# A change to a kernel

A Trainium2 kernel in Tile for eight cores. Each change is traced through the code before it is run; then its result is given, and at the end why.

## The inputs

From the reference program:

~~~python
D_MODEL = 1024
BATCH = 1
SEQ = 256
DEPTH = 2
N_EVEN = (DEPTH + 1) // 2
N_ODD = DEPTH // 2
HEAD_DIM = 64
N_HEADS = D_MODEL // HEAD_DIM
N_KV_HEADS = 4
GROUP = N_HEADS // N_KV_HEADS
Q_WIDTH = N_HEADS * HEAD_DIM
KV_WIDTH = N_KV_HEADS * HEAD_DIM
QKV_WIDTH = Q_WIDTH + 2 * KV_WIDTH
WINDOW = 128
BLOCK = 128
NEG_INF = -1e30
POOL_WINDOWS = (2, 4, 8, 16)
N_POOL_GROUPS = len(POOL_WINDOWS)
POOL_GROUP_DIM = D_MODEL // N_POOL_GROUPS
D_FF = 2816
N_EXPERTS = 8
TOP_K = 2
D_FF_EXPERT = 3584
RMS_EPS = 1e-5
kernel_name = "hybrid_swa_sink_alibi_pool_moe_trunk"
_drawn_inputs = setup_float32
def setup_float32(seed: int = 0) -> dict:
    key = jax.random.key(0)
    ks = jax.random.split(key, 24)
    f32 = jnp.float32
    nrm = lambda k, shape, scale: jax.random.normal(k, shape, f32) * scale
    gain = lambda k, shape: 1.0 + 0.05 * jax.random.normal(k, shape, f32)
    return {
        "x": jax.random.normal(ks[0], (BATCH, SEQ, D_MODEL), f32),
        "attn_norm": gain(ks[1], (N_EVEN, D_MODEL)),
        "attn_w_qkv": nrm(ks[2], (N_EVEN, D_MODEL, QKV_WIDTH), D_MODEL ** -0.5),
        "attn_sinks": nrm(ks[3], (N_EVEN, N_HEADS), 0.5),
        "attn_w_o": nrm(ks[4], (N_EVEN, Q_WIDTH, D_MODEL), Q_WIDTH ** -0.5),
        "ffn_norm": gain(ks[5], (N_EVEN, D_MODEL)),
        "ffn_w_gate": nrm(ks[6], (N_EVEN, D_MODEL, D_FF), D_MODEL ** -0.5),
        "ffn_w_up": nrm(ks[7], (N_EVEN, D_MODEL, D_FF), D_MODEL ** -0.5),
        "ffn_w_down": nrm(ks[8], (N_EVEN, D_FF, D_MODEL), D_FF ** -0.5),
        "pool_norm": gain(ks[9], (N_ODD, D_MODEL)),
        "pool_w": nrm(ks[10], (N_ODD, N_POOL_GROUPS, POOL_GROUP_DIM, POOL_GROUP_DIM), POOL_GROUP_DIM ** -0.5),
        "pool_scale": gain(ks[11], (N_ODD, D_MODEL)),
        "moe_norm": gain(ks[12], (N_ODD, D_MODEL)),
        "moe_w_router": nrm(ks[13], (N_ODD, D_MODEL, N_EXPERTS), D_MODEL ** -0.5),
        "moe_w_gate": nrm(ks[14], (N_ODD, N_EXPERTS, D_MODEL, D_FF_EXPERT), D_MODEL ** -0.5),
        "moe_w_up": nrm(ks[15], (N_ODD, N_EXPERTS, D_MODEL, D_FF_EXPERT), D_MODEL ** -0.5),
        "moe_w_down": nrm(ks[16], (N_ODD, N_EXPERTS, D_FF_EXPERT, D_MODEL), D_FF_EXPERT ** -0.5),
        "final_norm": gain(ks[17], (D_MODEL,)),
    }
def setup_float32(seed=0):
    import zlib
    import numpy as np
    out = dict(_drawn_inputs(seed))
    spreads = {}
    factors = {}
    for name, (base, spread) in spreads.items():
        noise = np.random.default_rng([zlib.crc32(name.encode()), seed]).standard_normal(out[name].shape)
        drawn = base * np.exp(spread * noise) if base else spread * noise
        out[name] = __import__('jax').numpy.asarray(drawn.astype(out[name].dtype))
    for name, factor in factors.items():
        out[name] = (out[name] * factor).astype(out[name].dtype)
    return out
def setup_inputs():
    return {k: jnp.asarray(v).astype(jnp.bfloat16) for k, v in setup_float32(0).items()}
~~~

## The kernel

This version passes the check below.

~~~python
import numpy as np
import ml_dtypes
from concourse import mybir
import concourse.bass as bass
A3 = ("core_a", "core_b", "hbm")
G8 = [list(range(8))]
BF = mybir.dt.bfloat16
F32 = mybir.dt.float32
AF = mybir.ActivationFunctionType
OP = mybir.AluOpType
EPS = 1e-5
C = 128
def input_shard_spec():
    return {
        "attn_sinks": (None, A3),
        "attn_w_o": (None, None, A3),
        "ffn_w_gate": (None, None, A3),
        "ffn_w_up": (None, None, A3),
        "ffn_w_down": (None, A3, None),
        "moe_w_gate": (None, A3, None, None),
        "moe_w_up": (None, A3, None, None),
        "moe_w_down": (None, A3, None, None),
    }
def _tables():
    q = np.arange(128)[:, None]
    key = np.arange(256)[None, :]
    dist = np.zeros((128, 2, 256), np.float32)
    for b in range(2):
        d = b * 128 + q - key
        dist[:, b, :] = np.where((d >= 0) & (d < 128), d, 1e33)
    slopes = np.exp2(-8.0 * np.arange(1, 17) / 16).astype(np.float32)
    core = np.zeros((8, 128, 2 + 8 + 256), np.float32)
    for r in range(8):
        core[r, :, 0:2] = -slopes[2 * r : 2 * r + 2]
        core[r, :, 2 + r] = 1.0
        tok = np.arange(32) + 32 * r
        for k in range(8):
            w = (2, 4, 8, 16)[k // 2]
            core[r, :, 10 + k * 32 : 10 + (k + 1) * 32] = 1.0 / np.minimum(tok + 1, w)
    bf = np.zeros((128, 3, 128), np.float32)
    bf[:, 0, :] = np.eye(128)
    bf[:, 1, :] = np.triu(np.ones((128, 128)), 1)
    bf[:, 2, :] = np.arange(128)[None, :]
    return dist.reshape(128, 512), core, bf.astype(ml_dtypes.bfloat16)
def kernel(tc, ins, outs):
    nc = tc.nc
    pid = nc.sync.partition_id()
    t_dist, t_core, t_bf = _tables()
    d_dist = nc.inline_tensor(t_dist, name="t_dist")
    d_core = nc.inline_tensor(t_core, name="t_core")
    d_bf = nc.inline_tensor(t_bf, name="t_bf")
    seq = []
    def exchange(dst, src, **kw):
        seq.append(0)
        with tc.collective(replica_groups=G8, shared_outs=[dst], sems=1, stream=f"e{len(seq)}") as cc:
            (r,) = cc.sems
            inc = cc.remote_dma_broadcast_einops(dst, src, remote_sem=r, **kw)
            cc.wait_inc(r, inc, acquire=[dst])
    with tc.sbuf_pool(name="keep", bufs=1) as kp, tc.psum_pool(name="ps", bufs=1) as pp:
        wg = kp.tile([128, 8, 3584], BF, name="wg")
        wu = kp.tile([128, 8, 3584], BF, name="wu")
        cbf = kp.tile([128, 3, 128], BF, name="cbf")
        core = kp.tile([128, 266], F32, name="core")
        gain = kp.tile([128, 48], F32, name="gain")
        eps = kp.tile([128, 1], F32, name="eps")
        onesb = kp.tile([128, 128], BF, name="onesb")
        x3T = kp.tile([128, 8, 32], F32, name="x3T")
        ident = cbf[:, 0, :]
        def ps(tag, shape, dt, name):
            return pp.tile(shape, dt, tag=tag, name=name)
        with tc.sbuf_pool(name="front", bufs=1) as fp:
            x_sb = fp.tile([128, 2, 1024], BF, name="x_sb", tag="T1")
            xv = ins["x"][0, :, :].rearrange("(t p) f -> p t f", p=128)
            for t in range(2):
                nc.sync.dma_start(out=x_sb[:, t, :], in_=xv[:, t, :])
            nc.gpsimd.dma_start(out=cbf[:], in_=d_bf[:, :, :])
            wqkv = fp.tile([128, 8, 320], BF, name="wqkv", tag="W6")
            wv_ = ins["attn_w_qkv"][0, :, :].rearrange("(k p) c -> p k c", p=128)
            nc.sync.dma_start(out=wqkv[:, :, 0:128], in_=wv_[:, :, bass.ds(pid * 128, 128)])
            kcol = (pid // 2) * 64
            nc.sync.dma_start(out=wqkv[:, :, 128:192], in_=wv_[:, :, bass.ds(kcol + 1024, 64)])
            nc.sync.dma_start(out=wqkv[:, :, 256:320], in_=wv_[:, :, bass.ds(kcol + 1280, 64)])
            g_raw = fp.tile([48, 128], BF, name="g_raw")
            for i, n in enumerate(["attn_norm", "ffn_norm", "pool_norm", "pool_scale", "moe_norm", "final_norm"]):
                src = ins[n][:] if n == "final_norm" else ins[n][0, :]
                nc.scalar.dma_start(out=g_raw[8 * i : 8 * i + 8, :], in_=src.rearrange("(k p) -> k p", p=128))
            nc.sync.dma_start(out=core[:], in_=d_core[bass.ds(pid, 1), :, :].rearrange("o p c -> (o p) c"))
            dist = fp.tile([128, 512], F32, name="dist")
            nc.gpsimd.dma_start(out=dist[:], in_=d_dist[:, :])
            xo = fp.tile([128, 2, 128], BF, name="xo")
            nc.sync.dma_start(out=xo[:], in_=xv[:, :, bass.ds(pid * 128, 128)])
            sink = fp.tile([128, 2], BF, name="sink")
            nc.gpsimd.dma_start(out=sink[:], in_=ins["attn_sinks"][0:1, :].partition_broadcast(128).rearrange("p o c -> p (o c)") if False else ins["attn_sinks"][0, :].partition_broadcast(128))
            wo = fp.tile([128, 8, 128], BF, name="wo")
            nc.sync.dma_start(out=wo[:], in_=ins["attn_w_o"][0, :, :].rearrange("(k p) c -> p k c", p=128))
            fg = fp.tile([128, 8, 352], BF, name="fg")
            fu = fp.tile([128, 8, 352], BF, name="fu")
            fd = fp.tile([128, 3, 1024], BF, name="fd")
            nc.sync.dma_start(out=fg[:], in_=ins["ffn_w_gate"][0, :, :].rearrange("(k p) c -> p k c", p=128))
            nc.sync.dma_start(out=fu[:], in_=ins["ffn_w_up"][0, :, :].rearrange("(k p) c -> p k c", p=128))
            nc.sync.dma_start(out=fd[:, 0:2, :], in_=ins["ffn_w_down"][0, 0:256, :].rearrange("(k p) c -> p k c", p=128))
            nc.sync.dma_start(out=fd[0:96, 2, :], in_=ins["ffn_w_down"][0, 256:352, :])
            wp = fp.tile([128, 4, 2, 256], BF, name="wp")
            nc.sync.dma_start(out=wp[:], in_=ins["pool_w"][0, :, :, :].rearrange("g (c p) d -> p g c d", p=128))
            wr = fp.tile([128, 8, 8], BF, name="wr")
            nc.gpsimd.dma_start(out=wr[:], in_=ins["moe_w_router"][0, :, :].rearrange("(k p) e -> p k e", p=128))
            mg = ins["moe_w_gate"][0, 0, :, :].rearrange("(k p) c -> p k c", p=128)
            mu = ins["moe_w_up"][0, 0, :, :].rearrange("(k p) c -> p k c", p=128)
            for j in range(7):
                for w, m_ in ((wg, mg), (wu, mu)):
                    for k in range(8):
                        nc.sync.dma_start(out=w[:, k, j * 512 : (j + 1) * 512], in_=m_[:, k, j * 512 : (j + 1) * 512])
            nc.vector.memset(eps[:], EPS)
            nc.vector.memset(onesb[:], 1.0)
            gp = ps("a", [128, 48], BF, "gp")
            nc.tensor.transpose(gp[:], g_raw[:], cbf[0:48, 0, 0:48])
            nc.vector.tensor_copy(out=gain[:], in_=gp[:])
            ssq = fp.tile([128, 2], F32, name="ssq")
            junk = fp.tile([128, 1024], BF, name="junk", tag="u0")
            junk2 = fp.tile([128, 1024], BF, name="junk2", tag="u1")
            nc.scalar.activation(out=junk[:], in_=x_sb[:, 0, :], func=AF.Square, accum_out=ssq[:, 0:1])
            nc.vector.scalar_tensor_tensor(out=junk2[:], in0=x_sb[:, 1, :], scalar=1.0, in1=x_sb[:, 1, :], op0=OP.mult, op1=OP.mult, accum_out=ssq[:, 1:2])
            rs = fp.tile([128, 2], F32, name="rs")
            nc.scalar.activation(out=rs[:], in_=ssq[:], func=AF.Sqrt, scale=1.0 / 1024, bias=eps[:])
            nc.vector.reciprocal(out=rs[:], in_=rs[:])
            xn = fp.tile([128, 2, 1024], BF, name="xn", tag="T2")
            xnT = fp.tile([128, 8, 256], BF, name="xnT", tag="T3")
            for t in range(2):
                nc.vector.tensor_scalar(out=xn[:, t, :], in0=x_sb[:, t, :], scalar1=rs[:, t : t + 1], scalar2=None, op0=OP.mult)
                xp = ps("bc"[t], [128, 8, 128], BF, f"xp{t}")
                for k in range(8):
                    nc.tensor.transpose(xp[:, k, :], xn[:, t, k * 128 : (k + 1) * 128], ident)
                nc.vector.tensor_tensor(out=xnT[:, :, t * 128 : (t + 1) * 128], in0=xp[:], in1=gain[:, 0:8].unsqueeze(2).to_broadcast([128, 8, 128]), op=OP.mult)
            xop = ps("d", [128, 2, 128], BF, "xop")
            for t in range(2):
                nc.tensor.transpose(xop[:, t, :], xo[:, t, :], ident)
            xoT = fp.tile([128, 256], F32, name="xoT")
            nc.scalar.copy(out=xoT[:], in_=xop[:].rearrange("p t c -> p (t c)"))
            nc.vector.tensor_copy(out=wqkv[:, :, 192:256], in_=wqkv[:, :, 128:192])
            qp = ps("e", [128, 256], F32, "qp")
            kpp = ps("f", [128, 256], F32, "kpp")
            vp = ps("g", [128, 2, 64], F32, "vp")
            for k in range(8):
                nc.tensor.matmul(qp[:], lhsT=wqkv[:, k, 0:128], rhs=xnT[:, k, :], start=(k == 0), stop=(k == 7))
            for k in range(8):
                nc.tensor.matmul(kpp[:], lhsT=wqkv[:, k, 128:256], rhs=xnT[:, k, :], start=(k == 0), stop=(k == 7))
            for t in range(2):
                for k in range(8):
                    nc.tensor.matmul(vp[:, t, :], lhsT=xnT[:, k, t * 128 : (t + 1) * 128], rhs=wqkv[:, k, 256:320], start=(k == 0), stop=(k == 7))
            qT = fp.tile([128, 256], BF, name="qT")
            kT = fp.tile([128, 256], BF, name="kT")
            v = fp.tile([128, 2, 64], BF, name="v")
            nc.scalar.activation(out=qT[:], in_=qp[:], func=AF.Copy, scale=0.125)
            nc.vector.tensor_copy(out=kT[:], in_=kpp[:])
            nc.scalar.copy(out=v[:], in_=vp[:])
            sk = fp.tile([128, 2], F32, name="sk")
            nc.vector.tensor_copy(out=sk[:], in_=sink[:])
            m = fp.tile([128, 2, 2], F32, name="m")
            den = fp.tile([128, 2, 2], F32, name="den")
            sd = fp.tile([128, 2, 2], F32, name="sd")
            oT = fp.tile([128, 256], BF, name="oT")
            for hh in range(2):
                lo = 64 * hh
                sp = ps("ab"[hh], [128, 2, 256], F32, f"sp{hh}")
                for b in range(2):
                    nc.tensor.matmul(sp[:, b, :], lhsT=qT[lo : lo + 64, b * 128 : (b + 1) * 128], rhs=kT[lo : lo + 64, :], start=True, stop=True)
                sb = fp.tile([128, 2, 256], F32, name=f"sb{hh}", tag=f"u{hh}")
                nc.vector.scalar_tensor_tensor(out=sb[:].rearrange("p b k -> p (b k)"), in0=dist[:], scalar=core[:, hh : hh + 1], in1=sp[:].rearrange("p b k -> p (b k)"), op0=OP.mult, op1=OP.add)
                nc.vector.tensor_reduce(out=m[:, hh, :], in_=sb[:], axis=mybir.AxisListType.X, op=OP.max)
                nc.vector.tensor_scalar(out=m[:, hh, :], in0=m[:, hh, :], scalar1=sk[:, hh : hh + 1], scalar2=-1.0, op0=OP.max, op1=OP.mult)
                p = fp.tile([128, 2, 256], F32, name=f"p{hh}")
                for b in range(2):
                    nc.scalar.activation(out=p[:, b, :], in_=sb[:, b, :], func=AF.Exp, bias=m[:, hh, b : b + 1], accum_out=den[:, hh, b : b + 1])
                    nc.scalar.activation(out=sd[:, hh, b : b + 1], in_=sk[:, hh : hh + 1], func=AF.Exp, bias=m[:, hh, b : b + 1])
                nc.vector.tensor_tensor(out=den[:, hh, :], in0=den[:, hh, :], in1=sd[:, hh, :], op=OP.add)
                nc.vector.reciprocal(out=den[:, hh, :], in_=den[:, hh, :])
                pb = fp.tile([128, 2, 256], BF, name=f"pb{hh}")
                nc.vector.tensor_tensor(out=pb[:], in0=p[:], in1=den[:, hh, :].unsqueeze(2).to_broadcast([128, 2, 256]), op=OP.mult)
                ptp = ps("cd"[hh], [128, 3, 128], BF, f"ptp{hh}")
                for i, (b, kt) in enumerate([(0, 0), (1, 0), (1, 1)]):
                    nc.tensor.transpose(ptp[:, i, :], pb[:, b, kt * 128 : (kt + 1) * 128], ident)
                pT = fp.tile([128, 3, 128], BF, name=f"pT{hh}")
                nc.vector.tensor_copy(out=pT[:], in_=ptp[:])
                op_ = ps("ef"[hh], [128, 256], F32, f"op{hh}")
                nc.tensor.matmul(op_[lo : lo + 64, 0:128], lhsT=v[:, 0, :], rhs=pT[:, 0, :], start=True, stop=True)
                nc.tensor.matmul(op_[lo : lo + 64, 128:256], lhsT=v[:, 0, :], rhs=pT[:, 1, :], start=True, stop=False)
                nc.tensor.matmul(op_[lo : lo + 64, 128:256], lhsT=v[:, 1, :], rhs=pT[:, 2, :], start=False, stop=True)
                nc.scalar.copy(out=oT[lo : lo + 64, :], in_=op_[lo : lo + 64, :])
            oA = fp.tile([128, 8, 256], BF, name="oA", tag="T1")
            exchange(oA[:], oT[:], repeat="R p f -> S p R f")
            for w in (fg, fu):
                for k in range(8):
                    nc.scalar.activation(out=w[:, k, :], in_=w[:, k, :], func=AF.Copy, scale=gain[:, 8 + k : 9 + k])
            for g in range(4):
                for c in range(2):
                    nc.scalar.activation(out=wp[:, g, c, :], in_=wp[:, g, c, :], func=AF.Copy, scale=gain[:, 16 + 2 * g + c : 17 + 2 * g + c])
            x1p = ps("g", [128, 256], F32, "x1p")
            for r in range(8):
                nc.tensor.matmul(x1p[:], lhsT=wo[:, r, :], rhs=oA[:, r, :], start=(r == 0), stop=(r == 7))
            x1s = fp.tile([128, 256], BF, name="x1s")
            nc.vector.tensor_tensor(out=x1s[:], in0=x1p[:], in1=xoT[:], op=OP.add)
            x1A = fp.tile([128, 8, 256], BF, name="x1A", tag="T2")
            exchange(x1A[:], x1s[:], repeat="R p f -> S p R f")
            sq = fp.tile([128, 8, 256], BF, name="sq", tag="T3")
            nc.vector.tensor_tensor(out=sq[:], in0=x1A[:], in1=x1A[:], op=OP.mult)
            msp = ps("h", [128, 256], F32, "msp")
            gps, ups = [], []
            MS = (128, 128, 96)
            for c in range(3):
                gpt = ps("abc"[c], [128, 256], F32, f"gpt{c}")
                upt = ps("def"[c], [128, 256], F32, f"upt{c}")
                for k in range(8):
                    nc.tensor.matmul(gpt[: MS[c], :], lhsT=fg[:, k, c * 128 : c * 128 + MS[c]], rhs=x1A[:, k, :], start=(k == 0), stop=(k == 7))
                for k in range(8):
                    nc.tensor.matmul(upt[: MS[c], :], lhsT=fu[:, k, c * 128 : c * 128 + MS[c]], rhs=x1A[:, k, :], start=(k == 0), stop=(k == 7))
                if c == 0:
                    for k in range(8):
                        nc.tensor.matmul(msp[:], lhsT=onesb[:], rhs=sq[:, k, :], start=(k == 0), stop=(k == 7))
                gps.append(gpt)
                ups.append(upt)
            rsb = fp.tile([128, 256], F32, name="rsb")
            nc.scalar.activation(out=rsb[:], in_=msp[:], func=AF.Sqrt, scale=1.0 / 1024, bias=eps[:])
            nc.vector.reciprocal(out=rsb[:], in_=rsb[:])
            aT = fp.tile([128, 3, 256], BF, name="aT")
            for c in range(3):
                M = MS[c]
                gs = fp.tile([128, 256], F32, name=f"gs{c}", tag=f"gs{c%2}")
                us = fp.tile([128, 256], F32, name=f"us{c}", tag=f"us{c%2}")
                nc.vector.tensor_tensor(out=gs[:M], in0=gps[c][:M], in1=rsb[:M], op=OP.mult)
                nc.scalar.activation(out=gs[:M], in_=gs[:M], func=AF.Silu)
                nc.vector.tensor_tensor(out=us[:M], in0=ups[c][:M], in1=rsb[:M], op=OP.mult)
                nc.vector.tensor_tensor(out=aT[:M, c, :], in0=gs[:M], in1=us[:M], op=OP.mult)
            ident8 = fp.tile([128, 128], BF, name="ident8")
            nc.vector.tensor_scalar(out=ident8[:], in0=ident, scalar1=0.125, scalar2=None, op0=OP.mult)
            snd = fp.tile([128, 8, 8, 48], BF, name="snd")
            nc.vector.memset(snd[:, 0, :, 0:16], 0.0)
            for kk in range(4):
                dp = ps("gabc"[kk], [128, 2, 256], F32, f"dp{kk}")
                for j in range(2):
                    k = 2 * kk + j
                    nc.tensor.matmul(dp[:, j, :], lhsT=ident8[:], rhs=x1A[:, k, :], start=True, stop=False)
                    for c in range(3):
                        nc.tensor.matmul(dp[:, j, :], lhsT=fd[: MS[c], c, k * 128 : (k + 1) * 128], rhs=aT[: MS[c], c, :], start=False, stop=(c == 2))
                    dst = snd[:, :, k, 16:48]
                    src = dp[:, j, :].rearrange("p (s t) -> p s t", s=8)
                    if j == 0:
                        nc.vector.tensor_copy(out=dst, in_=src)
                    else:
                        nc.scalar.copy(out=dst, in_=src)
                nc.vector.tensor_copy(out=snd[:, 1:8, 2 * kk : 2 * kk + 2, 0:16], in_=snd[:, 0:7, 2 * kk : 2 * kk + 2, 32:48])
            rcv = fp.tile([128, 8, 384], BF, name="rcv", tag="W6")
            exchange(rcv[:], snd[:].rearrange("p s k t -> p s (k t)"), rearrange="R p S f -> S p R f")
            x2p = ps("d", [128, 8, 48], F32, "x2p")
            for r in range(8):
                nc.tensor.matmul(x2p[:].rearrange("p k t -> p (k t)"), lhsT=ident, rhs=rcv[:, r, :], start=(r == 0), stop=(r == 7))
            x2 = fp.tile([128, 8, 48], F32, name="x2")
            nc.vector.tensor_copy(out=x2[:], in_=x2p[:])
            sq2 = fp.tile([128, 8, 48], BF, name="sq2")
            nc.scalar.activation(out=sq2[:], in_=x2p[:], func=AF.Square)
            ms2 = ps("e", [128, 48], F32, "ms2")
            for k in range(8):
                nc.tensor.matmul(ms2[:], lhsT=onesb[:], rhs=sq2[:, k, :], start=(k == 0), stop=(k == 7))
            rs2 = fp.tile([128, 48], F32, name="rs2")
            nc.scalar.activation(out=rs2[:], in_=ms2[:], func=AF.Sqrt, scale=1.0 / 1024, bias=eps[:])
            nc.vector.reciprocal(out=rs2[:], in_=rs2[:])
            h2 = fp.tile([128, 8, 48], F32, name="h2")
            nc.vector.tensor_tensor(out=h2[:], in0=x2[:], in1=rs2[:].unsqueeze(1).to_broadcast([128, 8, 48]), op=OP.mult)
            sw = fp.tile([128, 8, 32], F32, name="sw")
            s2 = fp.tile([128, 8, 48], F32, name="s2")
            s4 = fp.tile([128, 8, 48], F32, name="s4")
            s8 = fp.tile([128, 8, 48], F32, name="s8")
            def add(out, a, b):
                nc.vector.tensor_tensor(out=out, in0=a, in1=b, op=OP.add)
            add(sw[:, 0:2, :], h2[:, 0:2, 16:48], h2[:, 0:2, 15:47])
            add(s2[:, 2:8, 1:48], h2[:, 2:8, 1:48], h2[:, 2:8, 0:47])
            add(sw[:, 2:4, :], s2[:, 2:4, 16:48], s2[:, 2:4, 14:46])
            add(s4[:, 4:8, 3:48], s2[:, 4:8, 3:48], s2[:, 4:8, 1:46])
            add(sw[:, 4:6, :], s4[:, 4:6, 16:48], s4[:, 4:6, 12:44])
            add(s8[:, 6:8, 7:48], s4[:, 6:8, 7:48], s4[:, 6:8, 3:44])
            add(sw[:, 6:8, :], s8[:, 6:8, 16:48], s8[:, 6:8, 8:40])
            nc.vector.tensor_tensor(out=sw[:], in0=sw[:], in1=core[:, 10:266].rearrange("p (k t) -> p k t", k=8), op=OP.mult)
            pT2 = fp.tile([128, 8, 32], BF, name="pT2")
            nc.vector.tensor_tensor(out=pT2[:], in0=sw[:], in1=h2[:, :, 16:48], op=OP.subtract)
            yp = ps("f", [128, 8, 32], F32, "yp")
            for g in range(4):
                for j in range(2):
                    for c in range(2):
                        nc.tensor.matmul(yp[:, 2 * g + j, :], lhsT=wp[:, g, c, j * 128 : (j + 1) * 128], rhs=pT2[:, 2 * g + c, :], start=(c == 0), stop=(c == 1))
            nc.vector.tensor_tensor(out=x3T[:], in0=yp[:], in1=gain[:, 24:32].unsqueeze(2).to_broadcast([128, 8, 32]), op=OP.mult)
            nc.vector.tensor_tensor(out=x3T[:], in0=x3T[:], in1=x2[:, :, 16:48], op=OP.add)
            sq3 = fp.tile([128, 8, 32], BF, name="sq3")
            nc.scalar.activation(out=sq3[:], in_=x3T[:], func=AF.Square)
            ms3 = ps("g", [128, 32], F32, "ms3")
            for k in range(8):
                nc.tensor.matmul(ms3[:], lhsT=onesb[:], rhs=sq3[:, k, :], start=(k == 0), stop=(k == 7))
            rs3 = fp.tile([128, 32], F32, name="rs3")
            nc.scalar.activation(out=rs3[:], in_=ms3[:], func=AF.Sqrt, scale=1.0 / 1024, bias=eps[:])
            nc.vector.reciprocal(out=rs3[:], in_=rs3[:])
            h3 = fp.tile([128, 8, 32], F32, name="h3")
            nc.vector.tensor_tensor(out=h3[:], in0=x3T[:], in1=rs3[:].unsqueeze(1).to_broadcast([128, 8, 32]), op=OP.mult)
            nc.vector.tensor_tensor(out=h3[:], in0=h3[:], in1=gain[:, 32:40].unsqueeze(2).to_broadcast([128, 8, 32]), op=OP.mult)
            h3b = fp.tile([128, 8, 32], BF, name="h3b")
            nc.scalar.copy(out=h3b[:], in_=h3[:])
            wrf = fp.tile([128, 8, 8], F32, name="wrf")
            nc.vector.tensor_copy(out=wrf[:], in_=wr[:])
            lgp = ps("h", [16, 2, 8], F32, "lgp")
            for b in range(2):
                for k in range(8):
                    nc.tensor.matmul(lgp[:, b, :], lhsT=h3[:, k, b * 16 : (b + 1) * 16], rhs=wrf[:, k, :], start=(k == 0), stop=(k == 7))
            lg = fp.tile([16, 2, 8], F32, name="lg")
            nc.vector.tensor_copy(out=lg[:], in_=lgp[:])
            m8 = fp.tile([16, 2, 8], F32, name="m8")
            ex = fp.tile([16, 2, 8], F32, name="ex")
            dsum = fp.tile([16, 2], F32, name="dsum")
            snd2 = fp.tile([16, 2, 1032], BF, name="snd2", tag="T1")
            for b in range(2):
                nc.vector.max(out=m8[:, b, :], in_=lg[:, b, :])
            nc.vector.tensor_tensor(out=ex[:], in0=lg[:], in1=m8[:, :, 0:1].to_broadcast([16, 2, 8]), op=OP.subtract)
            nc.scalar.activation(out=ex[:], in_=ex[:], func=AF.Exp)
            for b in range(2):
                nc.vector.scalar_tensor_tensor(out=ex[:, b, :], in0=lg[:, b, :], scalar=m8[:, b, 1:2], in1=ex[:, b, :], op0=OP.is_ge, op1=OP.mult, accum_out=dsum[:, b : b + 1])
            nc.vector.reciprocal(out=dsum[:], in_=dsum[:])
            nc.vector.tensor_tensor(out=snd2[:, :, 1024:1032], in0=ex[:], in1=dsum[:].unsqueeze(2).to_broadcast([16, 2, 8]), op=OP.mult)
            for b in range(2):
                tp = ps("ab"[b], [16, 8, 128], BF, f"tp{b}")
                for k in range(8):
                    nc.tensor.transpose(tp[:, k, :], h3b[:, k, b * 16 : (b + 1) * 16], ident)
                if b == 0:
                    nc.vector.tensor_copy(out=snd2[:, b, 0:1024], in_=tp[:].rearrange("p k f -> p (k f)"))
                else:
                    nc.scalar.copy(out=snd2[:, b, 0:1024], in_=tp[:].rearrange("p k f -> p (k f)"))
            hA = kp.tile([128, 2, 1032], BF, name="hA")
            exchange(hA[:], snd2[:], repeat="R p b f -> S (R p) b f")
        with tc.sbuf_pool(name="late", bufs=1, reuse_waits="tile") as lp:
            wdt = [lp.tile([128, 8 if i < 3 else 4, 1024], BF, name=f"wd{i}", tag=f"wd{i}") for i in range(4)]
            md = ins["moe_w_down"][0, 0, :, :].rearrange("(k p) c -> p k c", p=128)
            for f in range(28):
                for h in range(2):
                    nc.sync.dma_start(out=wdt[f // 8][:, f % 8, h * 512 : (h + 1) * 512], in_=md[:, f, h * 512 : (h + 1) * 512])
            iota = cbf[:, 2, :]
            tmp = lp.tile([128, 2, 8], F32, name="tmp")
            ce = lp.tile([128, 2], F32, name="ce")
            nc.vector.tensor_tensor(out=tmp[:], in0=hA[:, :, 1024:1032], in1=core[:, 2:10].unsqueeze(1).to_broadcast([128, 2, 8]), op=OP.mult)
            nc.vector.tensor_reduce(out=ce[:], in_=tmp[:], axis=mybir.AxisListType.X, op=OP.add)
            mask = lp.tile([128, 2], F32, name="mask")
            maskb = lp.tile([128, 2], BF, name="maskb")
            nc.vector.tensor_scalar(out=mask[:], in0=ce[:], scalar1=0.0, scalar2=None, op0=OP.is_gt)
            nc.vector.tensor_copy(out=maskb[:], in_=mask[:])
            pos = ps("c", [128, 2], F32, "pos")
            nc.tensor.matmul(pos[:, 0:1], lhsT=cbf[:, 1, :], rhs=maskb[:, 0:1], start=True, stop=True)
            nc.tensor.matmul(pos[:, 1:2], lhsT=cbf[:, 1, :], rhs=maskb[:, 1:2], start=True, stop=False)
            nc.tensor.matmul(pos[:, 1:2], lhsT=onesb[:], rhs=maskb[:, 0:1], start=False, stop=True)
            poss = lp.tile([128, 2], F32, name="poss")
            nc.vector.tensor_copy(out=poss[:], in_=pos[:])
            S = lp.tile([128, 2, C], BF, name="S")
            SW = lp.tile([128, 2, C], BF, name="SW")
            for b in range(2):
                nc.vector.tensor_scalar(out=S[:, b, :], in0=iota[:, 0:C], scalar1=poss[:, b : b + 1], scalar2=mask[:, b : b + 1], op0=OP.is_equal, op1=OP.mult)
            for b in range(2):
                nc.vector.tensor_scalar(out=SW[:, b, :], in0=iota[:, 0:C], scalar1=poss[:, b : b + 1], scalar2=ce[:, b : b + 1], op0=OP.is_equal, op1=OP.mult)
            hT = lp.tile([128, 8, C], BF, name="hT")
            for i in range(2):
                hp = ps("de"[i], [128, 4, C], F32, f"hp{i}")
                for j in range(4):
                    k = 4 * i + j
                    for b in range(2):
                        nc.tensor.matmul(hp[:, j, :], lhsT=hA[:, b, k * 128 : (k + 1) * 128], rhs=S[:, b, :], start=(b == 0), stop=(b == 1))
                if i == 0:
                    nc.vector.tensor_copy(out=hT[:, 0:4, :], in_=hp[:])
                else:
                    nc.scalar.copy(out=hT[:, 4:8, :], in_=hp[:])
            stp = ps("f", [C, 2, 128], BF, "stp")
            for b in range(2):
                nc.tensor.transpose(stp[:, b, :], SW[:, b, :], ident)
            St = lp.tile([C, 8, 2, 16], BF, name="St")
            nc.vector.tensor_copy(out=St[:].rearrange("p s b t -> p b s t"), in_=stp[:].rearrange("p b (s t) -> p b s t", s=8))
            aE = lp.tile([128, 28, C], BF, name="aE")
            for j in range(7):
                gq = ps("gh"[j % 2], [128, 4, C], F32, f"gq{j}")
                uq = ps("ab"[j % 2], [128, 4, C], F32, f"uq{j}")
                for w, o in ((wg, gq), (wu, uq)):
                    for i in range(4):
                        f = 4 * j + i
                        for k in range(8):
                            nc.tensor.matmul(o[:, i, :], lhsT=w[:, k, f * 128 : (f + 1) * 128], rhs=hT[:, k, :], start=(k == 0), stop=(k == 7))
                sil = lp.tile([128, 4, C], F32, name=f"sil{j}", tag=f"sil{j%2}")
                nc.scalar.activation(out=sil[:], in_=gq[:], func=AF.Silu)
                nc.vector.tensor_tensor(out=aE[:, 4 * j : 4 * j + 4, :], in0=sil[:], in1=uq[:], op=OP.mult)
            yps = [ps("cd"[n], [C, 512], F32, f"yps{n}") for n in range(2)]
            for n in range(2):
                for f in range(28):
                    nc.tensor.matmul(yps[n][:], lhsT=aE[:, f, :], rhs=wdt[f // 8][:, f % 8, n * 512 : (n + 1) * 512], start=(f == 0), stop=(f == 27))
            y = lp.tile([C, 1024], BF, name="y")
            nc.vector.tensor_copy(out=y[:, 0:512], in_=yps[0][:])
            nc.scalar.copy(out=y[:, 512:1024], in_=yps[1][:])
            snd3 = lp.tile([128, 8, 8, 32], BF, name="snd3")
            Stf = St[:].rearrange("p s b t -> p (s b t)")
            for kk in range(4):
                zp = ps("efgh"[kk], [128, 2, 256], F32, f"zp{kk}")
                for j in range(2):
                    k = 2 * kk + j
                    nc.tensor.matmul(zp[:, j, :], lhsT=y[:, k * 128 : (k + 1) * 128], rhs=Stf, start=True, stop=True)
                dst = snd3[:, :, 2 * kk : 2 * kk + 2, :].rearrange("p s k t -> p k s t")
                src = zp[:].rearrange("p k (s t) -> p k s t", s=8)
                if kk % 2 == 0:
                    nc.vector.tensor_copy(out=dst, in_=src)
                else:
                    nc.scalar.copy(out=dst, in_=src)
            rcv3 = lp.tile([128, 8, 256], BF, name="rcv3")
            exchange(rcv3[:], snd3[:].rearrange("p s k t -> p s (k t)"), rearrange="R p S f -> S p R f")
            x4p = ps("a", [128, 8, 32], F32, "x4p")
            for r in range(8):
                nc.tensor.matmul(x4p[:].rearrange("p k t -> p (k t)"), lhsT=ident, rhs=rcv3[:, r, :], start=(r == 0), stop=(r == 7))
            x4 = lp.tile([128, 8, 32], F32, name="x4")
            nc.vector.tensor_tensor(out=x4[:], in0=x4p[:], in1=x3T[:], op=OP.add)
            sq4 = lp.tile([128, 8, 32], BF, name="sq4")
            nc.scalar.activation(out=sq4[:], in_=x4[:], func=AF.Square)
            ms4 = ps("b", [128, 32], F32, "ms4")
            for k in range(8):
                nc.tensor.matmul(ms4[:], lhsT=onesb[:], rhs=sq4[:, k, :], start=(k == 0), stop=(k == 7))
            rs4 = lp.tile([128, 32], F32, name="rs4")
            nc.scalar.activation(out=rs4[:], in_=ms4[:], func=AF.Sqrt, scale=1.0 / 1024, bias=eps[:])
            nc.vector.reciprocal(out=rs4[:], in_=rs4[:])
            nc.vector.tensor_tensor(out=x4[:], in0=x4[:], in1=rs4[:].unsqueeze(1).to_broadcast([128, 8, 32]), op=OP.mult)
            o4 = lp.tile([128, 8, 32], BF, name="o4")
            nc.vector.tensor_tensor(out=o4[:], in0=x4[:], in1=gain[:, 40:48].unsqueeze(2).to_broadcast([128, 8, 32]), op=OP.mult)
            otp = ps("c", [32, 8, 128], BF, "otp")
            for k in range(8):
                nc.tensor.transpose(otp[:, k, :], o4[:, k, :], ident)
            os_ = lp.tile([32, 1024], BF, name="os_")
            nc.vector.tensor_copy(out=os_[:, 0:512], in_=otp[:, 0:4, :].rearrange("p k f -> p (k f)"))
            nc.scalar.copy(out=os_[:, 512:1024], in_=otp[:, 4:8, :].rearrange("p k f -> p (k f)"))
            oF = lp.tile([32, 8, 1024], BF, name="oF", tag="wd0")
            exchange(oF[:], os_[:], repeat="R p f -> S p R f")
            nc.sync.dma_start(out=outs[0][0, :, :].rearrange("(r p) f -> p r f", p=32), in_=oF[:])
~~~

## The check

Each version is built for the chip and then run in the instruction-level simulator with its race detector on. The run must end, and the outputs must be finite and agree with the reference within bounds. A version can fail by a data race, a semaphore race, a deadlock, NaN or inf, wrong values, a read of memory that it has not written, or a refusal by the build. The simulator fills memory that was never written with NaN and refuses most reads of bytes that still belong to an earlier tile. Tile gives a tile its slot at its first write; tiles of one tag take their slots in the order in which the code first writes them, while other ready work may be reordered; a deadlock over slots is found when the kernel is built. The race detector takes semaphore waits and drains, with what follows from them, as order. Queue order serves between TensorE's matmuls and transposes, except in the row-tile case below; on another engine it does not order a compute instruction's write after an earlier compute instruction's read, whatever the distance. It also counts as data races, when nothing orders them, two engines on one PSUM bank and 32-partition quadrant, reads included; two matmuls from different row tiles of one tiling mode into one bank and quadrant; and two Pool instructions in which different Q7 cores both read or both write the same 16 partitions, the cores being counted from each operand's start partition. A wait on an engine's compute instruction covers its earlier compute instructions. Most reads of SBUF or PSUM bytes last written under another tensor's name are refused, padding included.

## Change 1, to the kernel above

~~~diff
--- before.py
+++ after.py
@@ -6,10 +6,10 @@
 G8 = [list(range(8))]
 BF = mybir.dt.bfloat16
 F32 = mybir.dt.float32
+I32 = mybir.dt.int32
 AF = mybir.ActivationFunctionType
 OP = mybir.AluOpType
 EPS = 1e-5
-C = 128
 def input_shard_spec():
     return {
         "attn_sinks": (None, A3),
@@ -37,10 +37,10 @@
         for k in range(8):
             w = (2, 4, 8, 16)[k // 2]
             core[r, :, 10 + k * 32 : 10 + (k + 1) * 32] = 1.0 / np.minimum(tok + 1, w)
-    bf = np.zeros((128, 3, 128), np.float32)
+    bf = np.zeros((128, 4, 128), np.float32)
     bf[:, 0, :] = np.eye(128)
     bf[:, 1, :] = np.triu(np.ones((128, 128)), 1)
-    bf[:, 2, :] = np.arange(128)[None, :]
+    bf[:, 2:4, :] = np.arange(256).reshape(1, 2, 128)
     return dist.reshape(128, 512), core, bf.astype(ml_dtypes.bfloat16)
 def kernel(tc, ins, outs):
     nc = tc.nc
@@ -59,7 +59,7 @@
     with tc.sbuf_pool(name="keep", bufs=1) as kp, tc.psum_pool(name="ps", bufs=1) as pp:
         wg = kp.tile([128, 8, 3584], BF, name="wg")
         wu = kp.tile([128, 8, 3584], BF, name="wu")
-        cbf = kp.tile([128, 3, 128], BF, name="cbf")
+        cbf = kp.tile([128, 4, 128], BF, name="cbf")
         core = kp.tile([128, 266], F32, name="core")
         gain = kp.tile([128, 48], F32, name="gain")
         eps = kp.tile([128, 1], F32, name="eps")
@@ -334,87 +334,137 @@
         with tc.sbuf_pool(name="late", bufs=1, reuse_waits="tile") as lp:
             wdt = [lp.tile([128, 8 if i < 3 else 4, 1024], BF, name=f"wd{i}", tag=f"wd{i}") for i in range(4)]
             md = ins["moe_w_down"][0, 0, :, :].rearrange("(k p) c -> p k c", p=128)
-            for f in range(28):
-                for h in range(2):
-                    nc.sync.dma_start(out=wdt[f // 8][:, f % 8, h * 512 : (h + 1) * 512], in_=md[:, f, h * 512 : (h + 1) * 512])
-            iota = cbf[:, 2, :]
+            for h in range(4):
+                for f in range(0, 28, 2):
+                    nc.sync.dma_start(out=wdt[f // 8][:, f % 8 : f % 8 + 2, h * 256 : (h + 1) * 256], in_=md[:, f : f + 2, h * 256 : (h + 1) * 256])
+            iota = cbf[:, 2:4, :].rearrange("p a c -> p (a c)")
             tmp = lp.tile([128, 2, 8], F32, name="tmp")
             ce = lp.tile([128, 2], F32, name="ce")
             nc.vector.tensor_tensor(out=tmp[:], in0=hA[:, :, 1024:1032], in1=core[:, 2:10].unsqueeze(1).to_broadcast([128, 2, 8]), op=OP.mult)
             nc.vector.tensor_reduce(out=ce[:], in_=tmp[:], axis=mybir.AxisListType.X, op=OP.add)
             mask = lp.tile([128, 2], F32, name="mask")
             maskb = lp.tile([128, 2], BF, name="maskb")
+            nc.vector.tensor_scalar(out=maskb[:], in0=ce[:], scalar1=0.0, scalar2=None, op0=OP.is_gt)
             nc.vector.tensor_scalar(out=mask[:], in0=ce[:], scalar1=0.0, scalar2=None, op0=OP.is_gt)
-            nc.vector.tensor_copy(out=maskb[:], in_=mask[:])
-            pos = ps("c", [128, 2], F32, "pos")
+            pos = ps("c", [128, 3], F32, "pos")
+            nc.tensor.matmul(pos[:, 2:3], lhsT=onesb[:], rhs=maskb[:, 0:1], start=True, stop=False)
+            nc.tensor.matmul(pos[:, 2:3], lhsT=onesb[:], rhs=maskb[:, 1:2], start=False, stop=True)
             nc.tensor.matmul(pos[:, 0:1], lhsT=cbf[:, 1, :], rhs=maskb[:, 0:1], start=True, stop=True)
             nc.tensor.matmul(pos[:, 1:2], lhsT=cbf[:, 1, :], rhs=maskb[:, 1:2], start=True, stop=False)
             nc.tensor.matmul(pos[:, 1:2], lhsT=onesb[:], rhs=maskb[:, 0:1], start=False, stop=True)
-            poss = lp.tile([128, 2], F32, name="poss")
+            cnt = lp.tile([128, 2], I32, name="cnt")
+            nc.vector.tensor_scalar(out=cnt[:, 0:1], in0=pos[:, 2:3], scalar1=1.0, scalar2=None, op0=OP.max)
+            poss = lp.tile([128, 3], F32, name="poss")
             nc.vector.tensor_copy(out=poss[:], in_=pos[:])
-            S = lp.tile([128, 2, C], BF, name="S")
-            SW = lp.tile([128, 2, C], BF, name="SW")
-            for b in range(2):
-                nc.vector.tensor_scalar(out=S[:, b, :], in0=iota[:, 0:C], scalar1=poss[:, b : b + 1], scalar2=mask[:, b : b + 1], op0=OP.is_equal, op1=OP.mult)
-            for b in range(2):
-                nc.vector.tensor_scalar(out=SW[:, b, :], in0=iota[:, 0:C], scalar1=poss[:, b : b + 1], scalar2=ce[:, b : b + 1], op0=OP.is_equal, op1=OP.mult)
-            hT = lp.tile([128, 8, C], BF, name="hT")
-            for i in range(2):
-                hp = ps("de"[i], [128, 4, C], F32, f"hp{i}")
-                for j in range(4):
-                    k = 4 * i + j
+            S = lp.tile([128, 2, 256], BF, name="S")
+            SW = lp.tile([128, 2, 256], BF, name="SW")
+            for b in range(2):
+                nc.vector.tensor_scalar(out=S[:, b, :], in0=iota, scalar1=poss[:, b : b + 1], scalar2=mask[:, b : b + 1], op0=OP.is_equal, op1=OP.mult)
+            nc.vector.tensor_scalar(out=cnt[:, 1:2], in0=poss[:, 2:3], scalar1=128.5, scalar2=255.0, op0=OP.is_gt, op1=OP.mult)
+            nE = nc.values_load(cnt[0:1, 0:1], engines=[nc.tensor.engine, nc.scalar.engine, nc.vector.engine], min_val=1, max_val=256)
+            nH = nc.values_load(cnt[0:1, 1:2], engines=[nc.tensor.engine], min_val=0, max_val=255)
+            pr, pr2 = nc.tensor.shape_register(0), nc.tensor.shape_register(1)
+            ar, vr = nc.scalar.shape_register(0), nc.vector.shape_register(0)
+            nc.tensor.move_shape([pr], [[(1, nE)]])
+            nc.tensor.move_shape([pr2], [[(1, nH + 1)]])
+            nc.scalar.move_shape([ar], [[(1, nE), (256, 2)]])
+            nc.vector.move_shape([vr], [[(1, nE), (256, 2)]])
+            def mm(o, lhsT, rhs, reg, **kw):
+                nc.tensor.matmul(o.shape_from_register(reg), lhsT=lhsT, rhs=rhs.shape_from_register(reg), **kw)
+            hT = lp.tile([128, 8, 256], BF, name="hT")
+            for i in range(4):
+                hp = ps("defg"[i], [128, 2, 256], F32, f"hp{i}")
+                for j in range(2):
+                    k = 2 * i + j
                     for b in range(2):
-                        nc.tensor.matmul(hp[:, j, :], lhsT=hA[:, b, k * 128 : (k + 1) * 128], rhs=S[:, b, :], start=(b == 0), stop=(b == 1))
-                if i == 0:
-                    nc.vector.tensor_copy(out=hT[:, 0:4, :], in_=hp[:])
+                        mm(hp[:, j, :], hA[:, b, k * 128 : (k + 1) * 128], S[:, b, :], pr, start=(b == 0), stop=(b == 1))
+                if i % 2 == 0:
+                    nc.vector.tensor_copy(out=hT[:, 2 * i : 2 * i + 2, :].shape_from_register(vr), in_=hp[:].shape_from_register(vr))
                 else:
-                    nc.scalar.copy(out=hT[:, 4:8, :], in_=hp[:])
-            stp = ps("f", [C, 2, 128], BF, "stp")
-            for b in range(2):
-                nc.tensor.transpose(stp[:, b, :], SW[:, b, :], ident)
-            St = lp.tile([C, 8, 2, 16], BF, name="St")
-            nc.vector.tensor_copy(out=St[:].rearrange("p s b t -> p b s t"), in_=stp[:].rearrange("p b (s t) -> p b s t", s=8))
-            aE = lp.tile([128, 28, C], BF, name="aE")
-            for j in range(7):
-                gq = ps("gh"[j % 2], [128, 4, C], F32, f"gq{j}")
-                uq = ps("ab"[j % 2], [128, 4, C], F32, f"uq{j}")
+                    nc.scalar.activation(out=hT[:, 2 * i : 2 * i + 2, :].shape_from_register(ar), in_=hp[:].shape_from_register(ar), func=AF.Copy)
+            for b in range(2):
+                nc.vector.tensor_scalar(out=SW[:, b, :], in0=iota, scalar1=poss[:, b : b + 1], scalar2=ce[:, b : b + 1], op0=OP.is_equal, op1=OP.mult)
+            aE = lp.tile([128, 28, 256], BF, name="aE")
+            St = lp.tile([128, 2, 8, 2, 16], BF, name="St")
+            for j in range(14):
+                gq = ps("ab"[j % 2], [128, 2, 256], F32, f"gq{j}")
+                uq = ps("ch"[j % 2], [128, 2, 256], F32, f"uq{j}")
+                if j < 2:
+                    nc.vector.memset(uq[:], 0.0)
                 for w, o in ((wg, gq), (wu, uq)):
-                    for i in range(4):
-                        f = 4 * j + i
+                    for i in range(2):
+                        f = 2 * j + i
                         for k in range(8):
-                            nc.tensor.matmul(o[:, i, :], lhsT=w[:, k, f * 128 : (f + 1) * 128], rhs=hT[:, k, :], start=(k == 0), stop=(k == 7))
-                sil = lp.tile([128, 4, C], F32, name=f"sil{j}", tag=f"sil{j%2}")
-                nc.scalar.activation(out=sil[:], in_=gq[:], func=AF.Silu)
-                nc.vector.tensor_tensor(out=aE[:, 4 * j : 4 * j + 4, :], in0=sil[:], in1=uq[:], op=OP.mult)
-            yps = [ps("cd"[n], [C, 512], F32, f"yps{n}") for n in range(2)]
-            for n in range(2):
-                for f in range(28):
-                    nc.tensor.matmul(yps[n][:], lhsT=aE[:, f, :], rhs=wdt[f // 8][:, f % 8, n * 512 : (n + 1) * 512], start=(f == 0), stop=(f == 27))
-            y = lp.tile([C, 1024], BF, name="y")
-            nc.vector.tensor_copy(out=y[:, 0:512], in_=yps[0][:])
-            nc.scalar.copy(out=y[:, 512:1024], in_=yps[1][:])
-            snd3 = lp.tile([128, 8, 8, 32], BF, name="snd3")
-            Stf = St[:].rearrange("p s b t -> p (s b t)")
-            for kk in range(4):
-                zp = ps("efgh"[kk], [128, 2, 256], F32, f"zp{kk}")
-                for j in range(2):
-                    k = 2 * kk + j
-                    nc.tensor.matmul(zp[:, j, :], lhsT=y[:, k * 128 : (k + 1) * 128], rhs=Stf, start=True, stop=True)
-                dst = snd3[:, :, 2 * kk : 2 * kk + 2, :].rearrange("p s k t -> p k s t")
-                src = zp[:].rearrange("p k (s t) -> p k s t", s=8)
-                if kk % 2 == 0:
-                    nc.vector.tensor_copy(out=dst, in_=src)
-                else:
-                    nc.scalar.copy(out=dst, in_=src)
-            rcv3 = lp.tile([128, 8, 256], BF, name="rcv3")
-            exchange(rcv3[:], snd3[:].rearrange("p s k t -> p s (k t)"), rearrange="R p S f -> S p R f")
-            x4p = ps("a", [128, 8, 32], F32, "x4p")
-            for r in range(8):
-                nc.tensor.matmul(x4p[:].rearrange("p k t -> p (k t)"), lhsT=ident, rhs=rcv3[:, r, :], start=(r == 0), stop=(r == 7))
+                            mm(o[:, i, :], w[:, k, f * 128 : (f + 1) * 128], hT[:, k, :], pr, start=(k == 0), stop=(k == 7))
+                sil = lp.tile([128, 2, 256], F32, name=f"sil{j}", tag=f"sil{j%2}")
+                if j < 2:
+                    nc.gpsimd.memset(sil[:], 0.0)
+                nc.scalar.activation(out=sil[:].shape_from_register(ar), in_=gq[:].shape_from_register(ar), func=AF.Silu)
+                nc.vector.tensor_tensor(out=aE[:, 2 * j : 2 * j + 2, :], in0=sil[:], in1=uq[:], op=OP.mult)
+                if j == 1:
+                    stp = ps("d", [128, 2, 2, 128], BF, "stp")
+                    for h in range(2):
+                        for b in range(2):
+                            nc.tensor.transpose(stp[:, h, b, :], SW[:, b, h * 128 : (h + 1) * 128], ident)
+                        nc.vector.tensor_copy(out=St[:, h, :, :, :].rearrange("p s b t -> p b s t"), in_=stp[:, h, :, :].rearrange("p b (s t) -> p b s t", s=8))
+            yT = wg[:, :, 0:256]
+            y = wg[:, :, 512:768]
+            snd3 = wu[:, :, 0:256]
+            rcv3 = wu[:, :, 512:768]
+            nc.gpsimd.memset(yT, 0.0)
+            def down(q):
+                yp_ = ps("ef"[q % 2], [128, 2, 256], F32, f"ytp{q}")
+                for j in range(2):
+                    k = 2 * q + j
+                    for f in range(28):
+                        mm(yp_[:, j, :], wdt[f // 8][:, f % 8, k * 128 : (k + 1) * 128], aE[:, f, :], pr, start=(f == 0), stop=(f == 27))
+                    if j == 0 and q > 0:
+                        turn(q - 1)
+                return yp_
+            vr2 = nc.vector.shape_register(1)
+            nc.vector.move_shape([vr2], [[(1, nE), (3584, 2)]])
+            def evict(q, yp_):
+                nc.vector.tensor_copy(out=yT[:, 2 * q : 2 * q + 2, :].shape_from_register(vr2), in_=yp_[:].shape_from_register(vr))
+            def turn(q):
+                tpp = ps("gh"[q % 2], [128, 2, 2, 128], BF, f"tpp{q}")
+                for j in range(2):
+                    for h in range(2):
+                        nc.tensor.transpose(tpp[:, j, h, :], yT[:, 2 * q + j, h * 128 : (h + 1) * 128], ident)
+                dst = y[:, 2 * q : 2 * q + 2, :].rearrange("p k (h c) -> p k h c", h=2)
+                nc.vector.tensor_copy(out=dst[:, :, 0, :], in_=tpp[:, :, 0, :])
+                nc.scalar.copy(out=dst[:, :, 1, :], in_=tpp[:, :, 1, :])
+            def scatter(q):
+                zp = ps("ab"[q % 2], [128, 2, 256], F32, f"zp{q}")
+                for j in range(2):
+                    k = 2 * q + j
+                    nc.tensor.matmul(zp[:, j, :], lhsT=y[:, k, 0:128], rhs=St[:, 0, :, :, :].rearrange("p s b t -> p (s b t)"), start=True, stop=False)
+                    mm(zp[:, j, :], y[:, k, 128:256], St[:, 1, :, :, :].rearrange("p s b t -> p (s b t)"), pr2, start=False, stop=True)
+                    dst = snd3[:, :, k * 32 : (k + 1) * 32]
+                    src = zp[:, j, :].rearrange("p (s t) -> p s t", s=8)
+                    if j == 0:
+                        nc.vector.tensor_copy(out=dst, in_=src)
+                    else:
+                        nc.scalar.copy(out=dst, in_=src)
+            def send(h):
+                exchange(rcv3[:, :, h * 128 : (h + 1) * 128], snd3[:, :, h * 128 : (h + 1) * 128], rearrange="R p S f -> S p R f")
+            for q in range(4):
+                yp_ = down(q)
+                if q > 0:
+                    scatter(q - 1)
+                evict(q, yp_)
+                if q == 2:
+                    send(0)
+            turn(3)
+            scatter(3)
+            send(1)
+            x4p = [ps("cd"[h], [128, 4, 32], F32, f"x4p{h}") for h in range(2)]
             x4 = lp.tile([128, 8, 32], F32, name="x4")
-            nc.vector.tensor_tensor(out=x4[:], in0=x4p[:], in1=x3T[:], op=OP.add)
             sq4 = lp.tile([128, 8, 32], BF, name="sq4")
-            nc.scalar.activation(out=sq4[:], in_=x4[:], func=AF.Square)
+            for h in range(2):
+                for r in range(8):
+                    nc.tensor.matmul(x4p[h][:].rearrange("p k t -> p (k t)"), lhsT=ident, rhs=rcv3[:, r, h * 128 : (h + 1) * 128], start=(r == 0), stop=(r == 7))
+                nc.vector.tensor_tensor(out=x4[:, 4 * h : 4 * h + 4, :], in0=x4p[h][:], in1=x3T[:, 4 * h : 4 * h + 4, :], op=OP.add)
+                nc.scalar.activation(out=sq4[:, 4 * h : 4 * h + 4, :], in_=x4[:, 4 * h : 4 * h + 4, :], func=AF.Square)
             ms4 = ps("b", [128, 32], F32, "ms4")
             for k in range(8):
                 nc.tensor.matmul(ms4[:], lhsT=onesb[:], rhs=sq4[:, k, :], start=(k == 0), stop=(k == 7))
@@ -424,12 +474,12 @@
             nc.vector.tensor_tensor(out=x4[:], in0=x4[:], in1=rs4[:].unsqueeze(1).to_broadcast([128, 8, 32]), op=OP.mult)
             o4 = lp.tile([128, 8, 32], BF, name="o4")
             nc.vector.tensor_tensor(out=o4[:], in0=x4[:], in1=gain[:, 40:48].unsqueeze(2).to_broadcast([128, 8, 32]), op=OP.mult)
-            otp = ps("c", [32, 8, 128], BF, "otp")
+            otp = ps("e", [32, 8, 128], BF, "otp")
             for k in range(8):
                 nc.tensor.transpose(otp[:, k, :], o4[:, k, :], ident)
             os_ = lp.tile([32, 1024], BF, name="os_")
             nc.vector.tensor_copy(out=os_[:, 0:512], in_=otp[:, 0:4, :].rearrange("p k f -> p (k f)"))
             nc.scalar.copy(out=os_[:, 512:1024], in_=otp[:, 4:8, :].rearrange("p k f -> p (k f)"))
-            oF = lp.tile([32, 8, 1024], BF, name="oF", tag="wd0")
-            exchange(oF[:], os_[:], repeat="R p f -> S p R f")
-            nc.sync.dma_start(out=outs[0][0, :, :].rearrange("(r p) f -> p r f", p=32), in_=oF[:])
+            oF = wg[0:32, :, 1024:2048]
+            exchange(oF, os_[:], repeat="R p f -> S p R f")
+            nc.sync.dma_start(out=outs[0][0, :, :].rearrange("(r p) f -> p r f", p=32), in_=oF)
~~~

### Trace

1. Hunks in order.
 - Header: adds `I32`, drops `C`.
 - `_tables`: the bf table grows from 3 to 4 rows of 128, so the iota is now 0..255.
 - `cbf` becomes `[128, 4, 128]`, 256 B per partition more.
 - The `wdt` loads go as 4 column quarters × 14 pairs of f.
 - `pos`/`poss` get a third column, with `cnt` (I32) and registers `nE`, `nH`. Shape registers are `pr`, `pr2`, `ar`, `vr`, later `vr2`.
 - `S`, `SW`, `hT`, `aE` widen to 256 columns. `hp` uses banks d,e,f,g.
 - The expert loop has 14 trips: `gq` on a/b, `uq` on c/h, `sil` on tags sil0/sil1, memsets only for `j < 2`, `stp` on d.
 - `yT`, `y`, `snd3`, `rcv3`, `oF` become slices of `wg`/`wu`. down uses e/f, turn g/h, scatter a/b.
 - The exchange is cut in two; `x4p` on c/d, `otp` on e.

2. Tables and iota. `np.arange(256).reshape(1, 2, 128)` fills rows 2 and 3, and `cbf[:, 2:4, :]` flattens to 256 contiguous values. Integers to 255 are exact in bf16. The DMA copies `d_bf[:, :, :]`, now four rows, into a four-row tile. No stale row remains; closed.

3. Down weights. For h=0, f=0 the load fills `wdt[0][:, 0:2, 0:256]`; for f=14 `wdt[1][:, 6:8, ...]`; for f=26 `wdt[3][:, 2:4, ...]`. An even f never straddles a group of 8, so all 28 × 1024 are covered before `down` reads them.

4. Space is close, so in bytes per partition.
 - keep: wg and wu 114688, cbf 1024, core 1088 padded, gain 192, eps 32, onesb 256, x3T 1024, hA 4128: 122432.
 - late: wdt 57344, six small tiles 224, S and SW 2048, hT 4096, aE 14336, St 1024, sil 2 × 2048, x4 1024, sq4 512, rs4 128, o4 512, os_ 2048: 87392.
 - The sum is 209824. The Trainium skill's SBUF page leaves about 208 KiB, so about 3,000 are left. The front pool adds up to about 86 KB, no more than late. It fits.

5. Counts. `pos[:, 2:3]` is the ones-matrix product with both mask columns: the number of tokens of this core's expert, the same on every partition. `cnt[:, 0:1]` is max(count, 1), written as int32 to SBUF by VectorE. `cnt[:, 1:2]` is 255 if the count passes 128.5, else 0. Both columns are written before `values_load` of `cnt[0:1, ...]`. With top 2 of 8 experts over 256 tokens the mean count is 64; a count of 256 on all eight cores is impossible, since 8 × 256 exceeds 512. So on some core nE is below 256, and with these random inputs on practically every one.

6. Could the three groups in bank c's `pos` disturb each other? Column 2's group stops before column 0 starts, and column 1 starts after column 0. Each start clears bits only, not data, as the Trainium skill's PSUM page says; finished columns keep their sums. Closed.

7. Gather. `mm` gives both output and moving operand nE elements. `hp[:, j, 0:nE]` is written, and the evictions read nE elements by 2 rows at step 256, matching `hp` and `hT`. Later `hT[:, k, :]` is read through `pr`, again nE. No unwritten tail is read here.

8. Expert loop, j = 0. `uq0` (bank c) is first written by `nc.vector.memset(uq[:], 0.0)`, all 512 words, then the matmuls fill `[:, i, 0:nE]`. `sil0` is zeroed whole by GpSimd, SBUF, legal. `gq0` is not zeroed, but it is read only through `ar`. The product
 `nc.vector.tensor_tensor(out=aE[:, 2 * j : 2 * j + 2, :], in0=sil[:], in1=uq[:], op=OP.mult)`
 reads all 256 columns of both rows without a register. At j = 0 every byte was written under its own name. j = 1 is the same with `sil1` and `uq1` in bank h.

9. j = 2. Are the zeros from j = 0 still usable? The code makes new tiles: `uq = ps("ch"[j % 2], ..., f"uq{j}")` gives `uq2`, and `sil = lp.tile(..., name=f"sil{j}", tag=f"sil{j%2}")` gives `sil2`. With bufs=1 they take the slots of `uq0` and `sil0`. The guard `if j < 2` is false, so no memset runs.
 - Writers of `uq2`: matmuls through `pr`, columns 0..nE-1 of each row.
 - Writer of `sil2`: the Silu activation through `ar`, nE columns by 2 rows.
 - Reader: the same full-width `tensor_tensor`, columns 0..255 of both.
 With nE = 64, columns 64..255 of each row were last written as `sil0` and `uq0`. Physically these are zeros (`uq0`) and zeros (`sil0`), so the product would be harmless on silicon. The check refuses most reads of bytes last written under another tensor's name. Nothing between the first write of `sil2` and the read covers the tail.

10. Does some line narrow that read? `aE[:, f, :]` is later read in `down` only through `pr`, so the tail is not needed, but `in0=sil[:]` and `in1=uq[:]` carry no `shape_from_register`. The read is full-width on all trips 2 to 13. The suspicion stands.

11. Remaining places. `yT`, `wg[:, :, 0:256]`, is zeroed whole under the name `wg`, after which `evict` writes nE columns with step 3584 (`vr2`), which is `wg`'s row. `turn` reads all 256 columns: written, same name. `y` gets both halves from VectorE and ScalarE. `snd3` gets k = 0..7 × 32 columns before each half is sent. `rcv3` and `oF` are declared in `shared_outs` of the exchange; its readiness handling lies out of sight.

12. Scatter with nH = 0. The second matmul adds one column, and with nH = 255 all 256. With at most 128 tokens, `SW` has no one at positions from 128 on, so `St[:, 1]` is zero and the skipped columns lose nothing. Values hold.

13. PSUM tags at the end. e/f for `ytp`, g/h for `tpp`, a/b for `zp` are taken alternately; `turn(q-1)` falls inside `down(q)` after `evict(q-1)`. `x4p` takes c and d, whose users `uq12` and `stp` are done by then. `ms4` follows `zp3` in b, `otp` follows `ytp2` in e. No cycle shows.

14. Weighing. The register and shape-register calls are the only legality unknown, and nothing printed speaks against them. The certain fault is at j = 2: `sil2` and `uq2` are read beyond nE, where the bytes still belong to `sil0` and `uq0`. It does not depend on the schedule and comes before the exchanges of the tail. The forecast is a refused read of another tile's data.

Verdict before the run: it reads memory that it has not written, or goes out of bounds (chance of passing: 8 in 100).

### Result

The version read memory that it had not written, or went out of bounds.

~~~text
concourse.bass_interp.WorkerFailure: Worker process crashed during simulation: 1 (exit code 1), 2 (exit code 1), 3 (exit code 1), 4 (exit code 1), 5 (exit code 1), 6 (exit code 1), 7 (exit code 1), 8 (exit code 1)
Worker 1 raised RuntimeError: Attempt to read data for sbuf tensor sil2_1013 (id: 101) accessed memory that's potentially conflicting with
- sil0_929 (line 399, id: 99)
(The other workers' errors are in this exception's `raised`, and on stderr.)
~~~

## Trying a fix

Step 9 found it: `sil2_1013` (id 101) is the third trip's tile, and `sil0_929` (line 399, id 99) last wrote its tail. A repair must keep zeroed tails under one name; `uq2` over `uq0` has the same slip, so both pairs become two lasting tiles.

~~~diff
--- before.py
+++ after.py
@@ -387,7 +387,9 @@
             aE = lp.tile([128, 28, 256], BF, name="aE")
             St = lp.tile([128, 2, 8, 2, 16], BF, name="St")
+            uqs = [ps("ch"[n], [128, 2, 256], F32, f"uq{n}") for n in range(2)]
+            sils = [lp.tile([128, 2, 256], F32, name=f"sil{n}", tag=f"sil{n}") for n in range(2)]
             for j in range(14):
                 gq = ps("ab"[j % 2], [128, 2, 256], F32, f"gq{j}")
-                uq = ps("ch"[j % 2], [128, 2, 256], F32, f"uq{j}")
+                uq = uqs[j % 2]
                 if j < 2:
                     nc.vector.memset(uq[:], 0.0)
@@ -397,5 +399,5 @@
                         for k in range(8):
                             mm(o[:, i, :], w[:, k, f * 128 : (f + 1) * 128], hT[:, k, :], pr, start=(k == 0), stop=(k == 7))
-                sil = lp.tile([128, 2, 256], F32, name=f"sil{j}", tag=f"sil{j%2}")
+                sil = sils[j % 2]
                 if j < 2:
                     nc.gpsimd.memset(sil[:], 0.0)
~~~

The memsets of the first two trips now zero the same tiles that all fourteen trips use, so the full-width product reads its tails under their own names. Space and banks stay the same. Bank c still passes from `pos` to `uq0` to `x4p0`, and bank h from `uq1` to `tpp1`. The main risk is a fault in the tail that the crash hid: shared slices of `wg` and `wu`, or the split exchange. Chance of passing: 77 in 100.

The patched version passed the check.

The pass confirms that tails zeroed under `sils` and `uqs` satisfy the check, and that the tail exchanges hold in the simulator. It only quiets the check: the patched version, not run on a chip, reads the same zeros as before and gives up no part of the change. "A repair must keep zeroed tails under one name" is too strong: a memset of `sil` and `uq` on each trip would cover them too. The `uq` hunk was not tested alone.

## Why change 1 failed

The rule is the check's: most reads of SBUF or PSUM bytes last written under another tensor's name are refused, padding included. Before the change, the matmuls and the Silu activation of every trip filled all `C` columns of each row, so the full-width product read only its own trip's bytes. By the code's dataflow a chip would get the same used values from the failing version (not run): the tails were zeros, and `aE` is read only through `pr`.

The trace in hindsight. The forecast before the run was right. Steps 8 to 10 decided it. Step 11's words that `snd3` gets k = 0..7 "before each half is sent" are too broad: before `send(0)` only k = 0..3 need be written, and these are the columns it sends; k = 4..7 are written for `send(1)`. Step 5's "on practically every one" is a guess about routing; the stop shows only that a tail existed on worker 1, whose error is printed. The failing run did not test the tail exchanges or the register calls after the stop; the patched version, with those lines unchanged, does in the simulator. The exposure of `uq2` is removed there too.

To carry over. When a loop narrows its writes by a runtime count, check every full-width read of a tile that is re-created under a tag on each trip: padding zeroed under an earlier tile's name does not count as written for the new one.
